# A change to a kernel

A Trainium2 kernel in raw Bass. Each change is traced through the code before it is run; then its result is given, and at the end why.

## The inputs

From the reference program:

~~~python
D_MODEL = 1024
BATCH = 1
SEQ = 256
DEPTH = 2
MEM_LEN = 256
N_EVEN = (DEPTH + 1) // 2
N_ODD = DEPTH // 2
MIX_WIDTH = D_MODEL
A_WIDTH = MIX_WIDTH // 2
A_CONV = 3
B_WIDTH = MIX_WIDTH - A_WIDTH
POOL_WINDOWS = (2, 4, 8, 16)
B_GROUP = B_WIDTH // len(POOL_WINDOWS)
IN_COLS = 3 * A_WIDTH + B_WIDTH
C_CONV = 31
XATTN_HEADS = 4
XATTN_HEAD_DIM = D_MODEL // XATTN_HEADS
D_FF = ((8 * D_MODEL // 3 + 255) // 256) * 256
N_EXPERTS = 8
TOP_K = 2
D_FF_EXPERT = 7 * D_MODEL // 2
EPS = 1e-6
DEPTH_2 = 1
CHUNK = 64
Q_BLOCK = 128
MEM_HEADS = 4
MEM_DIM = D_MODEL // MEM_HEADS
FOX_DIM = 64
FOX_W = D_MODEL // 4
FOX_HEADS = FOX_W // FOX_DIM
DIFF_QK_DIM = 32
DIFF_V_DIM = 2 * DIFF_QK_DIM
DIFF_W = D_MODEL // 4
DIFF_HEADS = DIFF_W // DIFF_V_DIM
HGRN_DIM = 128
HGRN_W = D_MODEL - FOX_W - DIFF_W
HGRN_HEADS = HGRN_W // HGRN_DIM
MIX_W = FOX_W + DIFF_W + HGRN_W
IN_SIZES = (FOX_W, FOX_W, FOX_W, FOX_HEADS, DIFF_W, DIFF_W, DIFF_W, HGRN_W, HGRN_W, HGRN_W, HGRN_W)
def setup_inputs(seed=0):
    out = dict(first_inputs(seed))
    for name, value in second_inputs(seed + 1).items():
        if name != "x":
            out[name + "_2"] = value
    return out
def setup_inputs(seed=0):
    import zlib
    import numpy as np
    out = dict(_drawn_inputs(seed))
    spreads = {}
    factors = {'xa_norm': 5.349,
     'lam_q2_2': 4.048,
     'lam_k2_2': 6.62,
     'diff_norm_g_2': 10.045,
     'hgrn_norm_g_2': 8.0,
     'fox_fb_2': 3.204,
     'lam_q1_2': 5.918,
     'lam_k1_2': 2.672}
    for name, (base, spread) in spreads.items():
        noise = np.random.default_rng([zlib.crc32(name.encode()), seed]).standard_normal(out[name].shape)
        drawn = base * np.exp(spread * noise) if base else spread * noise
        out[name] = jnp.asarray(drawn.astype(out[name].dtype))
    for name, factor in factors.items():
        out[name] = (out[name] * factor).astype(out[name].dtype)
    return out
~~~

## The kernel

This version passes the check below. Parts that the changes do not touch are left out, as marked.

~~~python
from contextlib import ExitStack
import numpy as np
import concourse.bass as bass
from concourse import mybir
F32 = mybir.dt.float32
F32R = mybir.dt.float32r
I32 = mybir.dt.int32
ALU = mybir.AluOpType
ACT = mybir.ActivationFunctionType
X = mybir.AxisListType.X
P = 128
T = 256
HALVES = T // P
D = 1024
KC = D // P
PANEL = 512
# ... lines 17 to 20 left out
EPS, LN_EPS = 1e-6, 1e-5
ALPHA = 2.0 ** 0.25
LAM_INIT = 0.2
WINDOWS = (2, 4, 8, 16)
# ... lines 25 to 31 stand in the diff
    r = np.arange(P)
    parts = []
    def put(name, a):
        CONST_COLS[name] = (sum(p.shape[1] for p in parts), a.shape[1])
# ... lines 36 to 66 left out
CONSTANTS, RESIDENT = constant_table()
VECTORS = [("ev_norm_mix", 8), ("ev_conv_a", 12), ("ev_pool_scale", 4), ("ev_norm_ffn", 8), ("od_norm_mix", 8),
# ... lines 69 to 73 left out
VEC_TILES = -(-sum(r for _, r in VECTORS) // P)
VEC_ROWS = sum(r for _, r in VECTORS)
VEC_LOADS = sum((VEC_AT[n] + r - 1) // P - VEC_AT[n] // P + 1 for n, r in VECTORS)
UNITS = []
UNIT = {}
# ... lines 79 to 105 stand in the diff
_unit("hq", "w_in_2", 1540, 512, True, "x")
# ... lines 107 to 109 left out
_unit("hi", "w_in_2", 2564, 512, False, "x")
# ... lines 111 to 117 stand in the diff
    2: dict(groups=4, members=4, chunks=1, slots=6, experts=16),
# ... lines 119 to 128 left out
def program(nc, ins, const_in, out):
    ctx = ExitStack()
    with ctx:
        def sb(name, shape, dt=F32):
            return ctx.enter_context(nc.sbuf_tensor(name, shape, dt))
        sems = {}
        def S(name):
            if name not in sems:
                sems[name] = ctx.enter_context(nc.semaphore(name))
            return sems[name]
# ... lines 139 to 146 left out
        H = sb("H", [P, HALVES, D])
        XS = sb("XS", [P, HALVES, D])
        XT = sb("XT", [P, KC, T])
        work = sb("work", [P, 12 * 1024])
        brow = sb("brow", [P, 2, D])
# ... lines 152 to 154 left out
        ps = ctx.enter_context(nc.psum_tensor("ps", [P, 8, 512], F32))
# ... lines 156 to 160 left out
        def w_(off, *shape):
            n = int(np.prod(shape))
            v = work[:, off:off + n]
            if len(shape) == 2:
                return v.rearrange("p (a b) -> p a b", b=shape[1])
            if len(shape) == 3:
                return v.rearrange("p (a b c) -> p a b c", b=shape[1], c=shape[2])
            return v
# ... lines 169 to 177 left out
        def vec(name, r=0):
            a = VEC_AT[name] + r
            return cols[:, a:a + 1]
        IDENT, ONES = c_("ident"), c_("ones")
        prob = {n: w_(8192 if n in (3, 4) else 0, 2, 4, T) for n in range(1, 6)}
        ssq, var, std, rstd = sm(2), sm(2), sm(2), sm(2)
# ... lines 184 to 211 left out
# ... lines 212 to 220 stand in the diff
        panels = []
        unit_panel, ffn_panel = {}, {}
        for u in range(len(UNITS) + 1):
# ... lines 224 to 232 left out
            if u == MOE1_AT:
                moe1_panel = len(panels)
# ... lines 235 to 265 left out
        def _(sync):
# ... lines 267 to 277 left out
            def experts(k, source):
# ... lines 279 to 290 left out
                turns = sync.value_load(count[0:1, k - 1:k], min_val=c["groups"], max_val=2 * c["groups"])
# ... lines 292 to 294 left out
                with sync.Else():
# ... lines 296 to 307 stand in the diff
            def first_mixture(kind, g, chunk, half):
# ... lines 309 to 312 left out
# ... lines 313 to 324 stand in the diff
# ... lines 325 to 329 left out
# ... lines 330 to 336 stand in the diff
                    v.rearrange("a k (r q) -> (a k r) q", q=P)
                at, done = VEC_AT[name], 0
                while done < rows:
                    t, r = divmod(at + done, P)
                    n = min(rows - done, P - r)
                    pool.dma_start(vrows[r:r + n, t, :], flat[done:done + n, :]).then_inc(S("vectors_loaded"), 16)
# ... lines 343 to 349 stand in the diff
            for dst, src in ((rbias, ins["router_b_2"]), (foxb, ins["fox_fb_2"][0]), (dgain, ins["diff_norm_g_2"][0]),
                             (hgain, ins["hgrn_norm_g_2"][0]), (lam4[:, 0, :], ins["lam_q1_2"][0]),
# ... lines 352 to 393 stand in the diff
        @block.tensor
        def _(pe):
            mm = nc.tensor.matmul
            seen = {"turn": 0}
            def project(name):
                u = UNIT[name]
                _, _, _, n, columns, src = UNITS[u]
# ... lines 401 to 416 left out
            def turn(src, ready, n):
                pe.wait_ge(S(ready), n)
                if seen["turn"]:
                    pe.wait_ge(S("columns_by_act"), seen["turn"])
                    pe.wait_ge(S("columns_by_vector"), seen["turn"])
                seen["turn"] += 1
                for kc in range(KC):
                    for tc in range(HALVES):
                        o = kc % 2 * T + tc * P
                        last = nc.tensor.transpose(ps[:, 4 + kc // 2, o:o + P], src[:, tc, kc * P:(kc + 1) * P], IDENT)
                last.then_inc(S("turned"), 1)
            def columns_ready():
                pe.wait_ge(S("columns_by_act"), seen["turn"])
                pe.wait_ge(S("columns_by_vector"), seen["turn"])
            def turn_probabilities(n):
                pe.wait_ge(S("probs_ready"), n)
                pr = prob[n]
                for h in range(4):
                    for mc in range(2):
                        for tc in range(2):
                            j = h * 2 + mc
                            last = nc.tensor.transpose(ps[:, 4 + j // 2, j % 2 * T + tc * P:j % 2 * T + (tc + 1) * P],
                                                       pr[:, tc, h, mc * P:(mc + 1) * P], IDENT)
# ... lines 440 to 459 stand in the diff
                    for h in range(4):
                        j = tc * 4 + h
                        for c in range(2):
# ... lines 463 to 469 stand in the diff
                                  PT[:, f // 2 * 2 + mc, :], start=(mc == 0), stop=(mc == 1))
                last.then_inc(S("attended"), 1)
                k = "ABC".index(tag) + 1
                pe.wait_ge(S("attended_by_act"), k)
                pe.wait_ge(S("attended_by_vector"), k)
                for j in range(2):
                    project(f"{tag}o{j}")
            pe.wait_ge(S("vectors_loaded"), 16 * VEC_LOADS)
# ... lines 478 to 505 stand in the diff
# ... lines 506 to 532 left out
            for f in range(1, FFN_TURNS):
# ... lines 534 to 548 stand in the diff
            last.then_inc(S("feature_sums"), 1)
            pe.wait_ge(S("squared"), 1)
            for kc in range(KC):
                last = mm(ps[:, 5, 0:T], ONES, SQ[:, kc, :], start=(kc == 0), stop=(kc == KC - 1))
            last.then_inc(S("feature_sums"), 1)
# ... lines 554 to 564 stand in the diff
# ... lines 565 to 579 left out
            def experts(k, x):
# ... lines 581 to 583 left out
                PR, PT, Y, HID = w_(0, 2, P), w_(256, 2, P), w_(512, D), w_(1536, 4, P)
# ... lines 585 to 654 left out
# ... lines 655 to 662 stand in the diff
# ... lines 663 to 666 left out
            PT = w_(10240, KC, T)
# ... lines 668 to 758 left out
            turn(XS, "xs_ready", 9)
# ... lines 760 to 770 stand in the diff
        def _(act):
# ... lines 772 to 790 stand in the diff
                act.wait_ge(S("turned"), n_["turn"])
                for kc in range(4):
                    src = ps[:, 4 + kc // 2, kc % 2 * T:kc % 2 * T + T]
                    if gain is None:
                        last = A(dst[:, kc, :], src, ACT.Copy)
                    else:
                        last = A(dst[:, kc, :], src, ACT.Copy, scale=vec(gain[0], gain[1] + kc))
                last.then_inc(S("columns_by_act"), 1)
            def take(name, dst, func=ACT.Copy, **kw):
                u = UNIT[name]
                unit_ready(act, u)
                A(dst, PAIRS[u % 2], func, **kw).then_inc(S(f"unit_read{u % 2}"), 1)
            def take_columns(name, dst):
                u = UNIT[name]
                unit_ready(act, u)
                A(dst, PAIRS[u % 2].rearrange("p a (b t) -> p (a b) t", t=T), ACT.Copy).then_inc(S(f"unit_read{u % 2}"), 1)
            def softmax(n, scale, dst, src_sbuf=None):
                act.wait_ge(S("softmax_bias"), n)
                for j in range(8):
                    src = ps[:, 4 + j // 2, j % 2 * T:j % 2 * T + T] if src_sbuf is None else src_sbuf[:, j // 4, j % 4, :]
                    last = A(dst[:, j // 4, j % 4, :], src, ACT.Exp, bias=nbias[:, j:j + 1], scale=scale,
                             accum_out=den[:, j:j + 1])
                last.then_inc(S("exponentials"), 1)
# ... lines 814 to 839 stand in the diff
            rms(H, "x_loaded", 16)
# ... lines 841 to 856 stand in the diff
                act.wait_ge(S("ffn_hidden_products"), f + 1)
# ... lines 858 to 865 stand in the diff
                u = UNIT[f"gate{j}"]
                unit_ready(act, u)
                if j:
# ... lines 869 to 887 stand in the diff
                N = len(halves)
                Y, SG = w_(512, D), w_(2048, PANEL)
                uses = {q: sum(1 for j in range(N) if j % NS == q) for q in range(NS)}
                def gathered_high(turn):
                    act.wait_ge(moe_sem(k, "gathered"), turn + 1)
                    if gain:
                        for kc in range(KC):
                            last = A(x_high[:, kc, :], ps[:, 5 + kc // 4, kc % 4 * P:kc % 4 * P + P], ACT.Copy,
                                     scale=vec(gain, kc))
# ... lines 897 to 903 left out
                with act.Fori(0, turns) as it:
# ... lines 905 to 911 left out
                    for j in range(N):
# ... lines 913 to 919 left out
                        A(w_high[:, j % SPLITS, :], ring[:, j % NS, :], ACT.Copy).then_inc(moe_sem(k, "high"), 1)
# ... lines 921 to 923 left out
                    A(Y[:, 0:512], ps[:, 2, :], ACT.Copy).then_inc(moe_sem(k, "outputs_by_act"), 1)
            rms(H, "h_updated", 4)
            columns(XT, ("od_norm_moe", 0))
# ... lines 927 to 938 stand in the diff
            unit_ready(act, u)
            A(w_(2048, 4, T), PAIRS[u % 2].rearrange("p a (b t) -> p (a b) t", t=T), ACT.Silu).then_inc(S(f"unit_read{u % 2}"), 1)
# ... lines 941 to 958 left out
            PR, PT = w_(8192, 2, 4, T), w_(10240, KC, T)
# ... lines 960 to 965 left out
            for lv in range(8):
# ... lines 967 to 971 left out
                A(w_(8192, 4, T), ps[:, 4:6, :].rearrange("p a (b t) -> p (a b) t", t=T), ACT.Exp).then_inc(S("level_exp"), 1)
# ... lines 973 to 984 stand in the diff
            experts(2, None)
            root()
        @block.vector
        def _(dve):
            V = nc.vector
            step = Steps(dve, S("vector_step"))
            n_ = {"sq": 0, "rt": 0, "xs": 0, "turn": 0, "b0": 0, "b1": 0}
            MUL, ADD, SUB = ALU.mult, ALU.add, ALU.subtract
# ... lines 993 to 996 left out
            def rms(src, dst, eps):
                n_["sq"] += 1
                dve.wait_ge(S("squares_summed"), n_["sq"])
                V.tensor_scalar(var, ssq, 1.0 / D, eps, MUL, ADD).then_inc(S("variance_ready"), 1)
                rsqrt()
                for tc in range(2):
                    last = V.tensor_scalar(dst[:, tc, :], src[:, tc, :], rstd[:, tc:tc + 1], None, MUL)
                last.then_inc(S("xs_ready"), 1)
            def columns(dst, gain):
                n_["turn"] += 1
                dve.wait_ge(S("turned"), n_["turn"])
                for kc in range(4, 8):
                    src = ps[:, 4 + kc // 2, kc % 2 * T:kc % 2 * T + T]
                    if gain is None:
                        last = V.tensor_copy(dst[:, kc, :], src)
                    else:
                        last = V.tensor_scalar(dst[:, kc, :], src, vec(gain[0], gain[1] + kc), None, MUL)
                last.then_inc(S("columns_by_vector"), 1)
            def take(name, dst):
                u = UNIT[name]
                unit_ready(dve, u)
                V.tensor_copy(dst, PAIRS[u % 2]).then_inc(S(f"unit_read{u % 2}"), 1)
            def take_columns(name, dst):
                u = UNIT[name]
                unit_ready(dve, u)
                V.tensor_copy(dst, PAIRS[u % 2].rearrange("p a (b t) -> p (a b) t", t=T)).then_inc(S(f"unit_read{u % 2}"), 1)
# ... lines 1023 to 1038 left out
            def row(b):
                n_[f"b{b}"] += 1
                dve.wait_ge(S(f"brow{b}_loaded"), 16 * n_[f"b{b}"])
                return brow[:, b, :]
            def layer_norm(signal):
                step(V.tensor_reduce(mean, H[:, :, :], X, ADD))
                step(V.tensor_scalar(mean, mean, 1.0 / D, None, MUL))
                for tc in range(2):
                    last = V.tensor_scalar(H[:, tc, :], H[:, tc, :], mean[:, tc:tc + 1], None, SUB)
                step(last)
                for tc in range(2):
                    last = V.tensor_tensor_reduce(out=XS[:, tc, :], in0=H[:, tc, :], in1=H[:, tc, :], scale=1.0, scalar=0.0,
                                                  op0=MUL, op1=ADD, accum_out=ssq[:, tc:tc + 1])
                step(last)
                V.tensor_scalar(var, ssq, 1.0 / D, LN_EPS, MUL, ADD).then_inc(S("variance_ready"), 1)
                rsqrt()
# ... lines 1055 to 1064 left out
            def scores_max(n, src, scale, out_n):
                step(V.tensor_reduce(mx, src, X, ALU.max))
                V.tensor_scalar(nbias, mx, -scale, None, MUL).then_inc(S("softmax_bias"), 1)
# ... lines 1068 to 1071 left out
                return V.tensor_tensor(flat, flat, rden.rearrange("p (a b) -> p a b", b=1).broadcast_to([P, 8, T]), MUL)
# ... lines 1073 to 1099 stand in the diff
            dve.wait_ge(S("x_loaded"), 16)
# ... lines 1101 to 1107 stand in the diff
# ... lines 1108 to 1111 left out
# ... lines 1112 to 1118 stand in the diff
                    wv = vec("ev_conv_a", 4 * k + b)
                    if k == 0:
                        last = V.tensor_scalar(CT[:, b, :], AP_[:, b, 0:T], wv, None, MUL)
                    else:
# ... lines 1123 to 1129 stand in the diff
# ... lines 1130 to 1136 left out
            dve.sem_inc(S("pooled"), 1)
            dve.wait_ge(S("mixed_by_act"), 1)
            dve.wait_ge(S("mixed_by_vector"), 1)
# ... lines 1140 to 1155 stand in the diff
                dve.wait_ge(S("ffn_silu"), f + 1)
# ... lines 1157 to 1160 left out
            dve.wait_ge(S("ffn_down_products"), FFN_TURNS)
# ... lines 1162 to 1174 stand in the diff
                unit_ready(dve, u)
                dve.wait_ge(S(f"unit_read{ug % 2}"), ug // 2 + 1)
# ... lines 1177 to 1186 stand in the diff
                    if k == 0:
# ... lines 1188 to 1191 left out
            dve.sem_inc(S("convolved"), 1)
# ... lines 1193 to 1196 left out
            V.tensor_tensor(SQ, CO, CO, MUL).then_inc(S("squared"), 1)
            dve.wait_ge(S("feature_sums"), 2)
            V.tensor_scalar(VAR, ps[:, 5, 0:T], 1.0 / D, EPS, MUL, ADD).then_inc(S("variance_ready"), 1)
            rsqrt(RST, STD)
            V.tensor_tensor(CO, CO, rep(RST), MUL).then_inc(S("standard"), 1)
            b = row(0)
            use_row(0, V.tensor_tensor(H[:, :, :], H[:, :, :], b.rearrange("p (a n) -> p a n", a=1).broadcast_to([P, 2, D]), ADD))
# ... lines 1204 to 1219 stand in the diff
# ... lines 1220 to 1226 left out
            def ranks(k):
                c = MOES[k]
                G, M = c["groups"], c["members"]
# ... lines 1230 to 1240 left out
            def experts(k, dst, gain):
                c = MOES[k]
                M, C, halves = c["members"], c["members"] * c["chunks"], stream(c)
                N, NS = len(halves), c["slots"]
# ... lines 1245 to 1322 left out
# ... lines 1323 to 1331 stand in the diff
            rsqrt()
            g = row(1)
            for tc in range(2):
# ... lines 1335 to 1343 stand in the diff
# ... lines 1344 to 1394 left out
            dve.sem_inc(S("fox_scored"), 1)
# ... lines 1396 to 1455 left out
# ... lines 1456 to 1474 stand in the diff
# ... lines 1475 to 1500 left out
            dve.sem_inc(S("h_final"), 1)
# ... lines 1502 to 1510 left out
    arrays, ins = {}, {}
# ... lines 1512 to 1514 left out
        ins[name] = nc.dram_tensor("in_" + name, a.shape, F32, kind="ExternalInput").ap()
    arrays["constants"] = CONSTANTS
    const_in = nc.dram_tensor("constants", CONSTANTS.shape, F32, kind="ExternalInput").ap()
# ... lines 1518 to 1521 left out
~~~

## The check

Each version is built for the chip and then run in the instruction-level simulator with its race detector on. The run must end, and the outputs must be finite and agree with the reference within bounds. A version can fail by a data race, a semaphore race, a deadlock, NaN or inf, wrong values, a read of memory that it has not written, or a refusal by the build. The simulator fills memory that was never written with NaN and refuses most reads of bytes that still belong to an earlier tile. The race detector takes semaphore waits and drains, with what follows from them, as order. Queue order serves between TensorE's matmuls and transposes, except in the row-tile case below; on another engine it does not order a compute instruction's write after an earlier compute instruction's read, whatever the distance. It also counts as data races, when nothing orders them, two engines on one PSUM bank and 32-partition quadrant, reads included; two matmuls from different row tiles of one tiling mode into one bank and quadrant; and two Pool instructions in which different Q7 cores both read or both write the same 16 partitions, the cores being counted from each operand's start partition. A wait on an engine's compute instruction covers its earlier compute instructions. Most reads of SBUF or PSUM bytes last written under another tensor's name are refused, padding included.

## Change 1, to the kernel above

~~~diff
--- before.py
+++ after.py
@@ -25,7 +25,6 @@
 CONV = 31
 MASKED = -1e30
 REMOVED = 3e38
-UPTO = 99
 HEAD_ORDER = (0, 2, 1, 3)
 CONST_COLS = {}
 def constant_table():
@@ -79,27 +78,30 @@
 def _unit(name, weight, c0, n, columns, src, layer=0):
     UNIT[name] = len(UNITS)
     UNITS.append((weight, layer, c0, n, columns, src))
-def _attention(tag, layer, wk, wv, wq, wo, v0):
+def _memory_units(tag, layer, wk, wv, v0):
     for j in range(2):
         _unit(f"{tag}k{j}", wk, j * PANEL, PANEL, True, "memory", layer)
     for j in range(2):
         _unit(f"{tag}v{j}", wv, v0 + j * PANEL, PANEL, False, "memory", layer)
+def _query_units(tag, layer, wq, wo):
     for j in range(2):
         _unit(f"{tag}q{j}", wq, j * PANEL, PANEL, True, "x", layer)
     for j in range(2):
         _unit(f"{tag}o{j}", wo, j * PANEL, PANEL, False, "attended", layer)
 for _j, _n in enumerate(("h", "gb", "gc", "u")):
     _unit("in_" + _n, "ev_w_in", _j * PANEL, PANEL, True, "x")
+_memory_units("A", 0, "xa_wkv", "xa_wkv", D)
 for _j in range(2):
     _unit(f"mix{_j}", "ev_w_out", _j * PANEL, PANEL, False, "mixed")
-_attention("A", 0, "xa_wkv", "xa_wkv", "xa_wq", "xa_wo", D)
+_query_units("A", 0, "xa_wq", "xa_wo")
 FFN_AT = len(UNITS)
 for _j in range(2):
     _unit(f"gate{_j}", "od_pw1_w", D + _j * PANEL, PANEL, True, "x")
     _unit(f"value{_j}", "od_pw1_w", _j * PANEL, PANEL, True, "x")
+_memory_units("B", 1, "xa_wkv", "xa_wkv", D)
 for _j in range(2):
     _unit(f"pw2_{_j}", "od_pw2_w", _j * PANEL, PANEL, False, "conformed")
-_attention("B", 1, "xa_wkv", "xa_wkv", "xa_wq", "xa_wo", D)
+_query_units("B", 1, "xa_wq", "xa_wo")
 MOE1_AT = len(UNITS)
 _unit("fqk", "w_in_2", 0, 512, True, "x")
 _unit("dqk", "w_in_2", 772, 512, True, "x")
@@ -111,7 +113,8 @@
 _unit("hg", "w_in_2", 3076, 512, False, "x")
 for _j in range(2):
     _unit(f"out{_j}", "w_out_2", _j * PANEL, PANEL, False, "x")
-_attention("C", 0, "mem_wk_2", "mem_wv_2", "mem_wq_2", "mem_wo_2", 0)
+_memory_units("C", 0, "mem_wk_2", "mem_wv_2", 0)
+_query_units("C", 0, "mem_wq_2", "mem_wo_2")
 FFN_TURNS = D_FF // T
 MOES = {
     1: dict(groups=8, members=1, chunks=7, slots=7, experts=8),
@@ -212,9 +215,8 @@
         CMAX = big_small[:, 574:575]
         TOT = big_small[:, 576:584]
         router1 = sb("router1", [P, KC, 8])
-        poolw = w_(11264, 4, P)
-        sources = {"x": XT, "memory": w_(2048, KC, T), "mixed": w_(6144, KC, T), "attended": w_(10240, KC, T),
-                   "conformed": w_(10240, KC, T)}
+        poolw = brow[:, 0, 0:512].rearrange("p (g n) -> p g n", n=P)
+        sources = {"x": XT, "memory": XT, "mixed": w_(10240, KC, T), "attended": XT, "conformed": w_(2304, KC, T)}
         PAIRS = [ps[:, 0:2, :], ps[:, 2:4, :]]
         def k_major(w, layer, c0, n):
             return w[layer, :, c0:c0 + n].rearrange("(k p) n -> p k n", p=P)
@@ -296,12 +298,10 @@
                     sync.nop()
                 if k == 1:
                     sync.wait_ge(moe_sem(k, "split"), turns * len(halves) + slots)
-            last = {0: 0, 1: 6, 2: 14, 3: 14 + 22, 4: 14 + 22 + 6}
-            n_dense = moe1_panel if UPTO >= 5 else last[UPTO]
+            last = {0: 0, 1: 10, 2: 14, 3: 36, 4: 46}
+            n_dense = moe1_panel
             for i in range(n_dense):
                 load(i, i >= SLOTS)
-            if UPTO < 6:
-                return
             for i in range(moe1_panel - SLOTS, moe1_panel):
                 sync.wait_ge(S(panels[i][1]), panels[i][2])
             gu1, dn1 = ins["od_moe_gu"], ins["od_moe_down"]
@@ -313,12 +313,8 @@
                 return gu1[0, bass.ds(g, 1), half * 512:(half + 1) * 512, c0:c0 + PANEL]\
                     .rearrange("a (k p) n -> p (a k) n", p=P)
             experts(1, first_mixture)
-            if UPTO < 8:
-                return
-            for i in range(moe1_panel, len(panels) if UPTO >= 10 else moe1_panel + 10):
+            for i in range(moe1_panel, len(panels)):
                 load(i, i - SLOTS >= moe1_panel)
-            if UPTO < 11:
-                return
             for i in range(len(panels) - SLOTS, len(panels)):
                 sync.wait_ge(S(panels[i][1]), panels[i][2])
             second = {"gate": ins["w1_2"], "up": ins["w3_2"], "down": ins["w2_2"]}
@@ -330,7 +326,7 @@
         @block.gpsimd
         def _(pool):
             pool.dma_start(H[:, :, :], ins["x"][0].rearrange("(a p) d -> p a d", p=P)).then_inc(S("x_loaded"), 16)
-            vrows = w_(10240, VEC_TILES, P)
+            vrows = w_(0, VEC_TILES, P)
             for name, rows in VECTORS:
                 v = ins[name]
                 flat = v.rearrange("a (r q) -> (a r) q", q=P) if len(v.shape) == 2 else \
@@ -343,7 +339,7 @@
                     done += n
             pool.dma_start(const[:, :], const_in[:, 0:RESIDENT]).then_inc(S("const_loaded"), 16)
             a, n = CONST_COLS["window"]
-            pool.dma_start(w_(8192, 4 * T), const_in[:, a:a + n]).then_inc(S("window_loaded"), 16)
+            pool.dma_start(w_(4736, 4 * T), const_in[:, a:a + n]).then_inc(S("window_loaded"), 16)
             pool.dma_start(poolw, ins["ev_pool_w"][0].rearrange("g c d -> c g d")).then_inc(S("poolw_loaded"), 16)
             pool.dma_start(router1[:, :, :], ins["od_router"][0].rearrange("(k p) e -> p k e", p=P)).then_inc(S("small_loaded"), 16)
             pool.dma_start(router, ins["router_w_2"].rearrange("(k p) e -> p k e", p=P)).then_inc(S("small_loaded"), 16)
@@ -352,42 +348,33 @@
                              (lam4[:, 1, :], ins["lam_k1_2"][0]), (lam4[:, 2, :], ins["lam_q2_2"][0]),
                              (lam4[:, 3, :], ins["lam_k2_2"][0])):
                 pool.dma_start(dst, src.partition_broadcast(P)).then_inc(S("small_loaded"), 16)
-            def memory(n, name):
-                if n == 0:
-                    pool.wait_ge(S("mixer_finished"), 1)
-                elif n == 1:
-                    pool.wait_ge(S("conv_finished"), 1)
-                else:
-                    pool.wait_ge(S("hybrid_finished"), 1)
-                pool.dma_start(w_(0, HALVES, D), ins[name][0].rearrange("(a p) d -> p a d", p=P)).then_inc(S("memory_loaded"), 16)
+            def memory(turns, name):
+                pool.wait_ge(S("turned"), turns)
+                pool.dma_start(XS[:, :, :], ins[name][0].rearrange("(a p) d -> p a d", p=P)).then_inc(S("memory_loaded"), 16)
             loads = {0: 0, 1: 0}
             def row(b, src):
                 if loads[b]:
                     pool.wait_ge(S(f"brow{b}_used"), loads[b])
                 loads[b] += 1
                 pool.dma_start(brow[:, b, :], src).then_inc(S(f"brow{b}_loaded"), 16)
+            row(1, ins["final_norm"].partition_broadcast(P))
+            memory(1, "mem")
+            pool.wait_ge(S("pool_mixed"), 1)
             row(0, ins["od_pw2_b"][0].partition_broadcast(P))
-            row(1, ins["final_norm"].partition_broadcast(P))
-            if UPTO >= 2:
-                memory(0, "mem")
-            if UPTO >= 5:
-                memory(1, "mem")
-            if UPTO >= 7:
-                row(0, ins["ln_in_g_2"].partition_broadcast(P))
-                row(1, ins["ln_in_b_2"].partition_broadcast(P))
-            if UPTO >= 8:
-                a = CONST_COLS["causal"][0]
-                row(0, const_in[:, a:a + D])
-                pool.wait_ge(S("fox_scored"), 1)
-                pool.dma_start(XT[:, :, :].rearrange("p k t -> p (k t)")[:, 0:a - RESIDENT], const_in[:, RESIDENT:a])\
-                    .then_inc(S("levels_loaded"), 16)
-                row(1, ins["ln_g_2"][0, 0].partition_broadcast(P))
-                row(0, ins["ln_b_2"][0, 0].partition_broadcast(P))
-            if UPTO >= 10:
-                memory(2, "mem_2")
-                for j in (1, 2):
-                    row(1, ins["ln_g_2"][0, j].partition_broadcast(P))
-                    row(0, ins["ln_b_2"][0, j].partition_broadcast(P))
+            memory(5, "mem")
+            row(0, ins["ln_in_g_2"].partition_broadcast(P))
+            row(1, ins["ln_in_b_2"].partition_broadcast(P))
+            a = CONST_COLS["causal"][0]
+            row(0, const_in[:, a:a + D])
+            pool.wait_ge(S("fox_scored"), 1)
+            pool.dma_start(XT[:, :, :].rearrange("p k t -> p (k t)")[:, 0:a - RESIDENT], const_in[:, RESIDENT:a])\
+                .then_inc(S("levels_loaded"), 16)
+            row(1, ins["ln_g_2"][0, 0].partition_broadcast(P))
+            row(0, ins["ln_b_2"][0, 0].partition_broadcast(P))
+            memory(10, "mem_2")
+            for j in (1, 2):
+                row(1, ins["ln_g_2"][0, j].partition_broadcast(P))
+                row(0, ins["ln_b_2"][0, j].partition_broadcast(P))
             pool.wait_ge(S("h_final"), 1)
             pool.dma_start(out[0].rearrange("(a p) d -> p a d", p=P), H[:, :, :]).then_inc(S("out_stored"), 16)
             pool.wait_ge(S("out_stored"), 16)
@@ -440,20 +427,20 @@
                 last.then_inc(S("probs_turned"), 1)
                 pe.wait_ge(S("probsT_by_act"), n)
                 pe.wait_ge(S("probsT_by_vector"), n)
-            def attention(tag, n, prepare):
-                prepare()
-                n_probs = n - (tag == "C")
+            def memory_projections(tag, ready, value):
+                turn(XS, ready, value)
+                columns_ready()
                 for j in range(2):
                     project(f"{tag}k{j}")
                 for j in range(2):
                     project(f"{tag}v{j}")
-                turn({"A": XS, "B": XS, "C": H}[tag], {"A": "xs_ready", "B": "xs_ready", "C": "h_ready"}[tag],
-                     {"A": 3, "B": 7, "C": 2}[tag])
+            def attention(tag, n, src, ready, value):
+                turn(src, ready, value)
                 columns_ready()
                 for j in range(2):
                     project(f"{tag}q{j}")
-                QT, KT, V, PT = w_(8192, KC, T), w_(4096, KC, T), w_(6144, HALVES, D), w_(2048, KC, T)
-                for name in (f"{tag}k1", f"{tag}v1", f"{tag}q0", f"{tag}q1"):
+                QT, KT, V, PT = w_(10240, KC, T), w_(6144, KC, T), w_(8192, HALVES, D), w_(2048, KC, T)
+                for name in (f"{tag}v0", f"{tag}v1", f"{tag}q0", f"{tag}q1"):
                     u = UNIT[name]
                     pe.wait_ge(S(f"unit_read{u % 2}"), u // 2 + 1)
                 for tc in range(2):
@@ -463,7 +450,7 @@
                             last = mm(ps[:, 4 + j // 2, j % 2 * T:j % 2 * T + T], QT[:, 2 * h + c, tc * P:(tc + 1) * P],
                                       KT[:, 2 * h + c, :], start=(c == 0), stop=(c == 1))
                 last.then_inc(S("scores_ready"), 1)
-                turn_probabilities(n_probs)
+                turn_probabilities(n - (tag == "C"))
                 for f in range(KC):
                     for mc in range(2):
                         last = mm(ps[:, 4 + f // 2, f % 2 * T:f % 2 * T + T], V[:, mc, f * P:(f + 1) * P],
@@ -478,28 +465,25 @@
             pe.wait_ge(S("const_loaded"), 16)
             for t in range(VEC_TILES):
                 n = min(P, VEC_ROWS - t * P)
-                last = nc.tensor.transpose(ps[:, 4, t * P:t * P + n], w_(10240, VEC_TILES, P)[0:n, t, :], IDENT[0:n, 0:n])
+                last = nc.tensor.transpose(ps[:, 4, t * P:t * P + n], w_(0, VEC_TILES, P)[0:n, t, :], IDENT[0:n, 0:n])
             last.then_inc(S("vectors_turned"), 1)
             pe.wait_ge(S("cols_ready"), 1)
             turn(XS, "xs_ready", 1)
             columns_ready()
             for n in ("h", "gb", "gc", "u"):
                 project("in_" + n)
+            memory_projections("A", "xs_ready", 2)
             pe.wait_ge(S("poolw_loaded"), 16)
             pe.wait_ge(S("pooled"), 1)
             for g in range(4):
-                last = mm(ps[:, 4 + g // 2, g % 2 * T:g % 2 * T + T], poolw[:, g, :], w_(5120, 4, T)[:, g, :],
+                last = mm(ps[:, 4 + g // 2, g % 2 * T:g % 2 * T + T], poolw[:, g, :], w_(0, 4, T)[:, g, :],
                           start=True, stop=True)
             last.then_inc(S("pool_mixed"), 1)
             pe.wait_ge(S("mixed_by_act"), 1)
             pe.wait_ge(S("mixed_by_vector"), 1)
             for j in range(2):
                 project(f"mix{j}")
-            if UPTO < 2:
-                return
-            attention("A", 1, lambda: (turn(w_(0, HALVES, D), "xs_ready", 2), columns_ready()))
-            if UPTO < 3:
-                return
+            attention("A", 1, XS, "xs_ready", 3)
             turn(XS, "xs_ready", 4)
             columns_ready()
             for u in (FFN_AT - 1, FFN_AT - 2):
@@ -534,15 +518,14 @@
                 hidden(f)
                 down(f - 1)
             down(FFN_TURNS - 1)
-            if UPTO < 4:
-                return
             pe.wait_ge(S("ffn_added"), 1)
             turn(XS, "xs_ready", 5)
             columns_ready()
             for j in range(2):
                 project(f"gate{j}")
                 project(f"value{j}")
-            CO, SQ = w_(4096, KC, T), w_(6144, KC, T)
+            memory_projections("B", "xs_ready", 6)
+            CO, SQ = w_(2304, KC, T), w_(0, KC, T)
             pe.wait_ge(S("convolved"), 1)
             for kc in range(KC):
                 last = mm(ps[:, 4, 0:T], ONES, CO[:, kc, :], start=(kc == 0), stop=(kc == KC - 1))
@@ -554,11 +537,7 @@
             pe.wait_ge(S("conformed"), 1)
             for j in range(2):
                 project(f"pw2_{j}")
-            if UPTO < 5:
-                return
-            attention("B", 2, lambda: (turn(w_(0, HALVES, D), "xs_ready", 6), columns_ready()))
-            if UPTO < 6:
-                return
+            attention("B", 2, XS, "xs_ready", 7)
             def route(k, ready, value, src):
                 turn(src, ready, value)
                 columns_ready()
@@ -655,8 +634,6 @@
                 pe.wait_ge(moe_sem(k, "picks_ready"), turns + 1)
             route(1, "xs_ready", 8, XS)
             experts(1, XS)
-            if UPTO < 8:
-                return
             turn(H, "h_ready", 1)
             columns_ready()
             for n in ("fqk", "dqk", "hq", "fv", "dv", "hf", "hi", "hg"):
@@ -760,11 +737,8 @@
             columns_ready()
             for j in range(2):
                 project(f"out{j}")
-            if UPTO < 10:
-                return
-            attention("C", 6, lambda: (turn(w_(0, HALVES, D), "memory_loaded", 48), columns_ready()))
-            if UPTO < 11:
-                return
+            memory_projections("C", "memory_loaded", 48)
+            attention("C", 6, H, "h_ready", 2)
             route(2, "h_ready", 3, H)
             experts(2, H)
         @block.scalar
@@ -772,19 +746,19 @@
             A = nc.scalar.activation
             n_ = {"sq": 0, "sqrt": 0, "turn": 0}
             step = Steps(act, S("scalar_step"))
-            def squares(src, ready, n):
+            def squares(src, ready, n, junk=XS):
                 act.wait_ge(S(ready), n)
                 if n_["sq"]:
                     act.wait_ge(S("variance_ready"), n_["sqrt"])
                 n_["sq"] += 1
-                step(A(XS[:, 0, :], src[:, 0, :], ACT.Square, accum_out=ssq[:, 0:1]))
-                A(XS[:, 1, :], src[:, 1, :], ACT.Square, accum_out=ssq[:, 1:2]).then_inc(S("squares_summed"), 1)
+                step(A(junk[:, 0, :], src[:, 0, :], ACT.Square, accum_out=ssq[:, 0:1]))
+                A(junk[:, 1, :], src[:, 1, :], ACT.Square, accum_out=ssq[:, 1:2]).then_inc(S("squares_summed"), 1)
             def root(n=2, src=None, dst=None):
                 n_["sqrt"] += 1
                 act.wait_ge(S("variance_ready"), n_["sqrt"])
                 A(dst if dst is not None else std, src if src is not None else var, ACT.Sqrt).then_inc(S("deviation_ready"), 1)
-            def rms(src, ready, n):
-                squares(src, ready, n)
+            def rms(src, ready, n, junk=XS):
+                squares(src, ready, n, junk)
                 root()
             def columns(dst, gain, banks=(4, 5)):
                 n_["turn"] += 1
@@ -814,26 +788,24 @@
             def probs_columns(n, dst):
                 act.wait_ge(S("probs_turned"), n)
                 A(dst[:, 0:4, :], ps[:, 4:6, :].rearrange("p a (b t) -> p (a b) t", t=T), ACT.Copy).then_inc(S("probsT_by_act"), 1)
-            def attention(tag, n, gain_mem, gain_x, ready):
-                layer = gain_mem
-                MT, KT, V, QT, PT, OT = (w_(o, KC, T) for o in (2048, 4096, 6144, 8192, 2048, 10240))
-                if tag != "C":
-                    rms(w_(0, HALVES, D), "memory_loaded", 16 * ("AB".index(tag) + 1))
-                    columns(MT, ("xa_norm_mem", 8 * layer))
-                else:
-                    columns(MT, None)
-                take_columns(f"{tag}k0", KT[:, 0:4, :])
-                take(f"{tag}v0", w_(6144, HALVES, D)[:, :, 0:512])
-                if tag != "C":
+            def memory_norm(tag):
+                rms(XS, "memory_loaded", 16 * ("ABC".index(tag) + 1), junk=w_(10240, HALVES, D))
+            def memory_projections(tag, gain):
+                columns(XT, gain)
+                for j in range(2):
+                    take_columns(f"{tag}k{j}", w_(6144, KC, T)[:, 4 * j:4 * j + 4, :])
+                for j in range(2):
+                    take(f"{tag}v{j}", w_(8192, HALVES, D)[:, :, j * 512:(j + 1) * 512])
+            def attention(tag, n, gain, ready):
+                QT, PT = w_(10240, KC, T), w_(2048, KC, T)
+                if ready:
                     rms(H, *ready)
-                    columns(XT, ("xa_norm", 8 * layer))
-                else:
-                    columns(XT, None)
+                columns(XT, gain)
                 take_columns(f"{tag}q0", QT[:, 0:4, :])
                 softmax(n, 1.0 / 16, w_(0, 2, 4, T))
                 probs_columns(n - (tag == "C"), PT)
                 act.wait_ge(S("attended"), "ABC".index(tag) + 1)
-                A(OT[:, 0:4, :], ps[:, 4:6, :].rearrange("p a (b t) -> p (a b) t", t=T), ACT.Copy).then_inc(S("attended_by_act"), 1)
+                A(XT[:, 0:4, :], ps[:, 4:6, :].rearrange("p a (b t) -> p (a b) t", t=T), ACT.Copy).then_inc(S("attended_by_act"), 1)
             act.wait_ge(S("vectors_turned"), 1)
             A(cols[:, 0:VEC_ROWS], ps[:, 4, 0:VEC_ROWS], ACT.Copy).then_inc(S("cols_ready"), 1)
             act.wait_ge(S("cols_ready"), 1)
@@ -841,16 +813,14 @@
             columns(XT, ("ev_norm_mix", 0))
             take_columns("in_h", w_(0, 4, T))
             take_columns("in_gb", w_(1024, 4, T))
+            memory_norm("A")
+            memory_projections("A", ("xa_norm_mem", 0))
             act.wait_ge(S("pool_mixed"), 1)
             for g in range(4):
-                last = A(w_(6144, KC, T)[:, 4 + g, :], ps[:, 4 + g // 2, g % 2 * T:g % 2 * T + T], ACT.Copy,
+                last = A(w_(10240, KC, T)[:, 4 + g, :], ps[:, 4 + g // 2, g % 2 * T:g % 2 * T + T], ACT.Copy,
                          scale=vec("ev_pool_scale", g))
             last.then_inc(S("mixed_by_act"), 1)
-            if UPTO < 2:
-                return
-            attention("A", 1, 0, 0, ("h_updated", 1))
-            if UPTO < 3:
-                return
+            attention("A", 1, ("xa_norm", 0), ("h_updated", 1))
             rms(H, "h_updated", 2)
             columns(XT, ("ev_norm_ffn", 0))
             for f in range(FFN_TURNS):
@@ -858,8 +828,6 @@
                 if f >= 2:
                     act.wait_ge(S("ffn_hidden"), f - 1)
                 A(w_(2048 + 512 * (f % 2), 512), PAIRS[f % 2][:, 0, :], ACT.Silu).then_inc(S("ffn_silu"), 1)
-            if UPTO < 4:
-                return
             rms(H, "ffn_added", 1)
             columns(XT, ("od_norm_mix", 0))
             for j in range(2):
@@ -869,19 +837,18 @@
                     act.wait_ge(S("glu"), 1)
                 src = PAIRS[u % 2].rearrange("p a (b t) -> p (a b) t", t=T)
                 for b in range(4):
-                    last = A(w_(0, 4, T)[:, b, :], src[:, b, :], ACT.Sigmoid, bias=vec("od_pw1_b", 8 + 4 * j + b))
+                    last = A(w_(2304, 4, T)[:, b, :], src[:, b, :], ACT.Sigmoid, bias=vec("od_pw1_b", 8 + 4 * j + b))
                 last.then_inc(S(f"unit_read{u % 2}"), 1)
-            root(src=w_(8448, T), dst=w_(8704, T))
+                if j == 0:
+                    memory_norm("B")
+            memory_projections("B", ("xa_norm_mem", 8))
+            root(src=w_(4608, T), dst=w_(4864, T))
             act.wait_ge(S("standard"), 1)
             for kc in range(KC):
-                last = A(w_(10240, KC, T)[:, kc, :], w_(4096, KC, T)[:, kc, :], ACT.Silu, scale=vec("od_ln_g", kc),
+                last = A(w_(2304, KC, T)[:, kc, :], w_(2304, KC, T)[:, kc, :], ACT.Silu, scale=vec("od_ln_g", kc),
                          bias=vec("od_ln_b", kc))
             last.then_inc(S("conformed"), 1)
-            if UPTO < 5:
-                return
-            attention("B", 2, 1, 1, ("h_updated", 3))
-            if UPTO < 6:
-                return
+            attention("B", 2, ("xa_norm", 8), ("h_updated", 3))
             def experts(k, gain):
                 c = MOES[k]
                 NS, C, halves = c["slots"], c["members"] * c["chunks"], stream(c)
@@ -927,12 +894,8 @@
             act.wait_ge(S("logit_gap"), 1)
             A(PAIRW[:, 1, :], PAIRW[:, 0, :], ACT.Exp).then_inc(S("gap_exp"), 1)
             experts(1, "od_norm_moe")
-            if UPTO < 7:
-                return
             rms(H, "moe_done", 1)
             root()
-            if UPTO < 8:
-                return
             columns(XT, None)
             take_columns("dqk", w_(1024, 4, T))
             u = UNIT["hq"]
@@ -973,12 +936,9 @@
             root(src=dss, dst=dstd)
             columns(XT, None)
             root()
-            if UPTO < 10:
-                return
-            attention("C", 6, 0, 0, None)
+            memory_projections("C", None)
+            attention("C", 6, None, None)
             root()
-            if UPTO < 11:
-                return
             columns(XT, None)
             act.wait_ge(S("logits_ready"), 2)
             A(LG, ps[:, 4, 0:32].rearrange("p (a e) -> p a e", e=16), ACT.Sigmoid).then_inc(S("router_scores"), 1)
@@ -1073,27 +1033,18 @@
             def probs_columns(n, dst):
                 dve.wait_ge(S("probs_turned"), n)
                 V.tensor_copy(dst[:, 4:8, :], ps[:, 6:8, :].rearrange("p a (b t) -> p (a b) t", t=T)).then_inc(S("probsT_by_vector"), 1)
-            def attention(tag, n, layer):
-                MT, KT, VV, QT, PT, OT = (w_(o, KC, T) for o in (2048, 4096, 6144, 8192, 2048, 10240))
-                if tag != "C":
-                    rms(w_(0, HALVES, D), w_(0, HALVES, D), EPS)
-                    columns(MT, ("xa_norm_mem", 8 * layer))
-                else:
-                    columns(MT, None)
-                take_columns(f"{tag}k1", KT[:, 4:8, :])
-                take(f"{tag}v1", w_(6144, HALVES, D)[:, :, 512:1024])
-                if tag != "C":
+            def attention(tag, n, gain):
+                QT, PT = w_(10240, KC, T), w_(2048, KC, T)
+                if gain:
                     rms(H, XS, EPS)
-                    columns(XT, ("xa_norm", 8 * layer))
-                else:
-                    columns(XT, None)
+                columns(XT, gain)
                 take_columns(f"{tag}q1", QT[:, 4:8, :])
                 dve.wait_ge(S("scores_ready"), n)
                 scores_max(n, ps[:, 4:8, :].rearrange("p a (b t) -> p (a b) t", t=T), 1.0 / 16, n)
                 normalise(n, w_(0, 2, 4, T)).then_inc(S("probs_ready"), 1)
                 probs_columns(n - (tag == "C"), PT)
                 dve.wait_ge(S("attended"), "ABC".index(tag) + 1)
-                V.tensor_copy(OT[:, 4:8, :], ps[:, 6:8, :].rearrange("p a (b t) -> p (a b) t", t=T)).then_inc(S("attended_by_vector"), 1)
+                V.tensor_copy(XT[:, 4:8, :], ps[:, 6:8, :].rearrange("p a (b t) -> p (a b) t", t=T)).then_inc(S("attended_by_vector"), 1)
                 for j in range(2):
                     add_unit(f"{tag}o{j}", j, ALPHA if tag == "C" else None)
                 update_done(f"{tag}o1")
@@ -1101,7 +1052,7 @@
             dve.wait_ge(S("cols_ready"), 1)
             rms(H, XS, EPS)
             columns(XT, ("ev_norm_mix", 0))
-            AP_, UP = w_(2048, 4, 258), w_(3200, 4, 272)
+            AP_, UP = w_(2048, 4, 258), w_(3084, 4, 272)
             V.memset(AP_, 0.0)
             step(V.memset(UP, 0.0))
             u = UNIT["in_gc"]
@@ -1112,7 +1063,10 @@
             take_columns("in_u", UP[:, :, 8:264])
             dve.wait_ge(S("unit_read0"), 2)
             dve.wait_ge(S("unit_read1"), 2)
-            CT, MIXT, INV, PO = w_(9216, 4, T), w_(6144, KC, T), w_(8192, 4, T), w_(5120, 4, T)
+            MIXT, INV, PO = w_(10240, KC, T), w_(4736, 4, T), w_(0, 4, T)
+            CT = MIXT[:, 0:4, :]
+            rms(XS, XS, EPS)
+            columns(XT, ("xa_norm_mem", 0))
             dve.wait_ge(S("window_loaded"), 16)
             for k in range(3):
                 for b in range(4):
@@ -1123,7 +1077,7 @@
                         last = V.scalar_tensor_tensor(CT[:, b, :], AP_[:, b, k:k + T], wv, CT[:, b, :], MUL, ADD)
                 step(last)
             V.tensor_tensor(MIXT[:, 0:4, :], CT, w_(1024, 4, T), MUL).then_inc(S("mixed_by_vector"), 1)
-            SA, SB_ = w_(4352, 272), w_(4640, 272)
+            SA, SB_ = w_(4172, 272), w_(4444, 272)
             for g, win in enumerate(WINDOWS):
                 cur, size, nxt = UP[:, g, :], 1, SA
                 while size < win:
@@ -1140,16 +1094,9 @@
             for j in range(2):
                 add_unit(f"mix{j}", j)
             update_done("mix1")
-            dve.sem_inc(S("mixer_finished"), 1)
             dve.sem_inc(S("h_updated"), 1)
-            if UPTO < 2:
-                dve.sem_inc(S("h_final"), 1)
-                return
-            attention("A", 1, 0)
+            attention("A", 1, ("xa_norm", 0))
             dve.sem_inc(S("h_updated"), 1)
-            if UPTO < 3:
-                dve.sem_inc(S("h_final"), 1)
-                return
             rms(H, XS, EPS)
             columns(XT, ("ev_norm_ffn", 0))
             for f in range(FFN_TURNS):
@@ -1162,13 +1109,10 @@
             V.tensor_tensor(H[:, :, :], H[:, :, :], ps[:, 4:8, :].rearrange("p (a b) n -> p a (b n)", a=2), ADD)\
                 .then_inc(S("ffn_added"), 1)
             dve.wait_ge(S("ffn_added"), 1)
-            if UPTO < 4:
-                dve.sem_inc(S("h_final"), 1)
-                return
             rms(H, XS, EPS)
             columns(XT, ("od_norm_mix", 0))
-            HC, CO, SQ = w_(1024, KC, 286), w_(4096, KC, T), w_(6144, KC, T)
-            MEAN, VAR, STD, RST = w_(8192, T), w_(8448, T), w_(8704, T), w_(8960, T)
+            HC, CO, SQ = w_(0, KC, 286), w_(2304, KC, T), w_(0, KC, T)
+            MEAN, VAR, STD, RST = w_(4352, T), w_(4608, T), w_(4864, T), w_(5120, T)
             step(V.memset(HC, 0.0))
             for j in range(2):
                 u, ug = UNIT[f"value{j}"], UNIT[f"gate{j}"]
@@ -1177,10 +1121,13 @@
                 src = PAIRS[u % 2].rearrange("p a (b t) -> p (a b) t", t=T)
                 for b in range(4):
                     last = V.scalar_tensor_tensor(HC[:, 4 * j + b, 15:15 + T], src[:, b, :], vec("od_pw1_b", 4 * j + b),
-                                                  w_(0, 4, T)[:, b, :], ADD, MUL)
+                                                  w_(2304, 4, T)[:, b, :], ADD, MUL)
                 last.then_inc(S(f"unit_read{u % 2}"), 1)
                 dve.wait_ge(S(f"unit_read{u % 2}"), u // 2 + 1)
                 dve.sem_inc(S("glu"), 1)
+                if j == 0:
+                    rms(XS, XS, EPS)
+            columns(XT, ("xa_norm_mem", 8))
             for k in range(CONV):
                 for kc in range(KC):
                     wv = vec("od_dw_w", KC * k + kc)
@@ -1204,16 +1151,9 @@
             for j in range(2):
                 add_unit(f"pw2_{j}", j)
             update_done("pw2_1")
-            dve.sem_inc(S("conv_finished"), 1)
             dve.sem_inc(S("h_updated"), 1)
-            if UPTO < 5:
-                dve.sem_inc(S("h_final"), 1)
-                return
-            attention("B", 2, 1)
+            attention("B", 2, ("xa_norm", 8))
             dve.sem_inc(S("h_updated"), 1)
-            if UPTO < 6:
-                dve.sem_inc(S("h_final"), 1)
-                return
             def first_best(values, a, n, best, pick, tmp):
                 v3 = lambda t: t.rearrange("p (a n) -> p a n", n=1).broadcast_to([P, a, n])
                 iom = IOM[:, 0:n].rearrange("p (a n) -> p a n", a=1).broadcast_to([P, a, n])
@@ -1323,9 +1263,6 @@
             ranks(1)
             experts(1, H, "od_norm_moe")
             dve.sem_inc(S("moe_done"), 1)
-            if UPTO < 7:
-                dve.sem_inc(S("h_final"), 1)
-                return
             n_["sq"] += 1
             dve.wait_ge(S("squares_summed"), n_["sq"])
             V.tensor_scalar(var, ssq, 1.0 / D, EPS, MUL, ADD).then_inc(S("variance_ready"), 1)
@@ -1335,9 +1272,6 @@
                 last = V.scalar_tensor_tensor(H[:, tc, :], H[:, tc, :], rstd[:, tc:tc + 1], g, MUL, MUL)
             use_row(1, last)
             layer_norm("h_ready")
-            if UPTO < 8:
-                dve.sem_inc(S("h_final"), 1)
-                return
             columns(XT, None)
             take_columns("fqk", w_(0, 4, T))
             dve.wait_ge(S("small_loaded"), 16 * 10)
@@ -1456,19 +1390,13 @@
             V.tensor_tensor(OH, OH, w_(6144, 2, 512), MUL).then_inc(S("xs_ready"), 1)
             dve.wait_ge(S("xs_ready"), 9)
             columns(XT, None)
-            dve.sem_inc(S("hybrid_finished"), 1)
             for j in range(2):
                 add_unit(f"out{j}", j, ALPHA)
             update_done("out1")
             layer_norm("h_ready")
-            if UPTO < 10:
-                dve.sem_inc(S("h_final"), 1)
-                return
-            attention("C", 6, 0)
+            columns(XT, None)
+            attention("C", 6, None)
             layer_norm("h_ready")
-            if UPTO < 11:
-                dve.sem_inc(S("h_final"), 1)
-                return
             V.tensor_scalar(XS[:, :, :], H[:, :, :], ALPHA, None, MUL)
             columns(XT, None)
             dve.wait_ge(S("router_scores"), 1)
~~~

### Trace

1. The hunks, in diff order.
 - `UPTO` and its early returns are removed throughout.
 - Units are reordered. The memory k/v units of A come before `mix`, and those of B before `pw2`. C is unchanged in order.
 - `poolw` moves to `brow[:, 0, 0:512]`. `sources` now reads memory and attended from XT, mixed from 10240 and conformed from 2304.
 - Sync loads all panels. `vrows` moves to 0 and the window to 4736.
 - Pool: `memory(turns, name)` waits on `turned` (1, 5, 10) and writes XS instead of `w_(0, HALVES, D)`. `row(0)` first waits `pool_mixed`.
 - PE: `memory_projections` turns XS. QT is at 10240, KT at 6144, V at 8192.
 - Act: `squares` takes a junk buffer. `memory_norm` uses 10240. OT goes to XT, and the sigmoid and conv buffers move.
 - DVE: AP_, UP, SA, SB_, CT, PO, HC, CO, SQ and the statistics move. `rms(XS, XS, EPS)` is added twice. Three `*_finished` increments go.

2. Unit order against PE order. Units are h, gb, gc, u (0-3), Ak0, Ak1, Av0, Av1 (4-7), mix (8, 9), Aq (10, 11), Ao (12, 13), so `FFN_AT` is 14. PE projects in that order. After the FFN it runs gate0, value0, gate1, value1, Bk, Bv, pw2, Bq, Bo, also as listed. Parities alternate and every unit is read once, so the thresholds `u // 2 + 1` still match.

3. First mixer layout. AP_ is 2048+1032 = 3080; UP is 3084+1088 = 4172; SA is 4172..4444; SB_ is 4444..4716; INV is 4736..5760; KT and V are 6144..10240; MIXT is 10240..12288. Nothing live overlaps. PO at 0 replaces `in_h`. DVE's use of `in_h` with `in_gc` is in a left-out line, but `dve.wait_ge(S("unit_read0"), 2)` covers that unit before PO is written.

4. Does the window or vector load collide? `vrows` at 0 is transposed before `vectors_turned`, and Act waits for that before it ever takes `in_h`. The window region is touched by no earlier printed writer. `poolw` shares brow 0 with `od_pw2_b`, yet `pool.wait_ge(S("pool_mixed"), 1)` puts the second DMA after the last matmul that reads poolw.

5. Memory A. Pool waits `turned` 1, so PE has read XS. Act waits `memory_loaded` 16, squares XS into 10240, and increments `squares_summed` to 2. DVE waits for that, then rewrites XS in place and raises `xs_ready` to 2. PE turns XS as turn 2. CT, at 10240, is written by DVE after its wait on `squares_summed`, so Act's junk write is ordered before it. Act's own later write there follows the `variance_ready` wait, which closes the write pair.

6. Could the pool-mix matmuls hit banks 4 and 5 while columns are being read? `memory_projections` runs `columns_ready()` with turn 2 before the projections, so both readers are done. KT and V are complete before scores through the v0 and v1 waits; Act takes k0 and k1 before v0. Attended results go into XT only after `attended`, which follows every PE read of XT by the q projections.

7. Deadlock question for A: PE needs `xs_ready` 2 before mix, DVE supplies it before pooling, Act supplies k/v reads before waiting `pool_mixed`, and Pool needs only `turned` 1. No cycle appears.

8. Memory B. Turns are 1 input, 2 memory A, 3 query A, 4 FFN, 5 gate, so `memory(5, "mem")` follows the gate turn. Between turn 5 and `xs_ready` 6 the printed accesses to XS are the DMA, Act's squares and DVE's in-place scaling, chained by `memory_loaded` 32 and `squares_summed`. Act does gate0, norm, gate1; DVE does value0, glu, rms, value1. Each side's wait is raised before the other blocks.

9. Conv layout: HC 0..2288, sigmoid 2304..3328, CO 2304..4352, statistics 4352..5376. DVE waits for its own value1 read before CO overwrites the sigmoid. SQ reuses HC after convolution; the closing steps are partly in left-out lines, but SQ also needs the first feature sum, which follows `convolved`. Act's root addresses 4608 and 4864 equal VAR and STD. Silu in place follows `standard`.

10. Memory C. Turn 6 is memory B, 7 query B, 8 `route(1, ...)`, 9 `turn(H, "h_ready", 1)`, 10 `turn(XS, "xs_ready", 9)` in the printed calls. Pool then issues mem_2 into XS after `pool.wait_ge(S("turned"), 10)`. Who else touches XS after turn 10? DVE's sequence is `columns(XT, None)`, `add_unit("out0")`, `add_unit("out1")`, `update_done("out1")`, `layer_norm("h_ready")`. Inside `layer_norm` stands `V.tensor_tensor_reduce(out=XS[:, tc, :], in0=H[:, tc, :], ...)` for tc 0 and 1. That writes both halves of XS as scratch.

11. Is there an edge between that write and the DMA? Pool waits only for `turned` 10, raised before the out projections, and then for nothing from DVE. DVE's layer norm waits for the out units and for `squares`-free statistics; no printed wait there names `memory_loaded`. PE projects out0 and out1 without waiting on the DMA. So the DMA write of XS and the DVE write of XS are unordered. The removed `memory` wrote `w_(0, HALVES, D)`, which `layer_norm` does not touch.

12. Does PE's read close it? `memory_projections("C", "memory_loaded", 48)` calls `turn(XS, ...)`, which waits for the DMA and for the columns of turn 10, both earlier than layer_norm. DVE reaches its turn-11 columns only after `layer_norm`, so even the reader can see squares of centred H rather than mem_2. The PE read and the DVE write of XS are unordered too. Waiting for `h_ready` 2 comes only in the later `attention("C", 6, H, "h_ready", 2)`.

13. Remaining places. The later `layer_norm` and `XS[:, :, :]` scaling follow C's attention. C's unit order is unaltered, and QT, KT, V and PT mirror B. The tail of `layer_norm` is left out, but the XS output is printed. `last` in sync is unused and harmless.

14. The A and B paths close. In C, the mem_2 DMA into XS, PE's transpose of it, and the DVE scratch write into XS lack any order on every schedule. Wrong values may follow, but the missing order comes first; nothing stops the run before it. Expected: a data race on XS during the layer norm after the second mixer.

Verdict before the run: it fails with a data race (chance of passing: 4 in 100).

### Result

The version failed with a data race.

~~~text
RaceCondition: Single-core race (core 0)
WRITE(XS) without proper synchronization with prior op READ(XS) which is PE instruction #6376, but this WRITE is only synchronized with PE instructions through #6375.
Prior Instruction I-4210 :  PE Matmult wait:S[columns_by_vector]>=10 out=[dt.float32@ps_set+2048:[[4096, 128], [1, 128]]] in=[dt.float32@const_set:[[640, 128], [1, 128]], dt.float32@XS_set:[[2048, 128], [1, 128]]] start_tensor_calc=True stop_tensor_calc=True is_transpose=True tile_size=(128, 128) tile_position=(0, 0) 
Current Instruction I-7103 : DVE TENSOR_TENSOR_REDUCE wait:S[vector_step]>=131 out=[dt.float32@XS_set:[[2048, 128], [1, 1024]], dt.float32@small_set:[[512, 128], [1, 1]]] in=[dt.float32@H_set:[[2048, 128], [1, 1024]], dt.float32@H_set:[[2048, 128], [1, 1024]], 0, 1] isa_opcode=174 verify=True op_name=TENSOR_TENSOR_REDUCE rd1_en=True subdim=0 shape=CustomDveShape.TTSS imm2=0.0 row=1 perf_max=0 stateful=False 
~~~

## Trying a fix

Step 12 found this pair: I-4210 is PE's turn 11 of `XS`, reading mem_2 (it waits `columns_by_vector` 10); I-7103 is the `tensor_tensor_reduce` in `layer_norm`. The mem_2 DMA needs an edge from that norm, which `h_ready` 2 supplies.

~~~diff
--- before.py
+++ after.py
@@ -372,4 +372,5 @@
             row(1, ins["ln_g_2"][0, 0].partition_broadcast(P))
             row(0, ins["ln_b_2"][0, 0].partition_broadcast(P))
+            pool.wait_ge(S("h_ready"), 2)
             memory(10, "mem_2")
             for j in (1, 2):
~~~

The scratch writes precede `h_ready` 2, then come the DMA, `memory_loaded` 48 and PE's turn 11, so both races close. The risk is a cycle, but the norm needs only out0, out1, Act's root and rows queued before this wait; nothing in it needs mem_2. The third `h_ready` increment follows C's attention, hence this wait. The likely increment at the norm's left-out end and a second fault in C remain small risks. Chance of passing: 90 in 100.

The patched version passed the check.

The pass confirms the `h_ready` 2 edge in the simulator; the patched version was not run on a chip. It cures the overwrite and keeps `mem_2` in `XS`, but gives up the load's overlap with the out projections and the norm. The forecast's "needs only out0, out1, Act's root and rows" rests partly on left-out lines of `layer_norm`. Giving that norm other scratch, such as `w_(0, HALVES, D)`, might keep the overlap.

## Why change 1 failed

The deciding rule, from the Trainium skill's architecture page, is that engines synchronise only through semaphores. Before the change, the same scratch write was safe because memory was loaded into, and turned from, `w_(0, HALVES, D)`, which the printed part of `layer_norm` does not touch. A chip could give wrong values: squares of centred H can replace `mem_2` before PE reads it.

The trace in hindsight. The forecast before the first run was right. Step 12 decided it: "The PE read and the DVE write of XS are unordered too", the reported pair.

Step 12 is false where it says "both earlier than layer_norm": in the failing version `memory_loaded` 48 has no order with the norm, as step 11 found. Step 14 is false in saying the DMA and "PE's transpose of it" are among accesses that "lack any order": that transpose waits for `memory_loaded` 48; only DVE's write is unordered with each.

Step 1 is false in listing `AP_` among the buffers that move: it is `w_(2048, 4, 258)` on both sides of the diff.

Step 10's turn count crossed left-out lines; the message's wait for `columns_by_vector` 10 on a transpose of `XS` confirms it. Steps 3, 9 and 13 also met left-out lines. The other pair, DMA against DVE, is ordered in the patched version by the wait for `h_ready` 2. That version's pass settles the doubts on the A and B paths for the check only.

To carry over. When a load is moved into a buffer that a helper uses as scratch, check each call of that helper, and find the wait or chain of waits that orders its write before the load or after the last read of the data.
